# A change to a kernel

A Trainium2 kernel in raw Bass. Each change is traced through the code before it is run; then its result is given, and at the end why.

## The inputs

From the reference program:

~~~python
D_MODEL = 1024
BATCH = 1
SEQ = 512
DEPTH = 2
N_A_LAYERS = DEPTH // 2
N_B_LAYERS = DEPTH - N_A_LAYERS
EPS = 1e-5
N_MOD = 9
D_FF = 2816
FFN_HALF = 0.5
SSM_EXPAND = 2
D_INNER = SSM_EXPAND * D_MODEL
SSM_HEADDIM = 64
SSM_HEADS = D_INNER // SSM_HEADDIM
SSM_GROUPS = 8
SSM_STATE = 128
CONV_WIDTH = 4
CHUNK = 128
CONV_DIM = D_INNER + 2 * SSM_GROUPS * SSM_STATE
IN_PROJ_DIM = D_INNER + CONV_DIM + SSM_HEADS
ATT_HEADS = 16
KV_HEADS = 4
HEAD_DIM = 64
WINDOW = 128
kernel_name = "yoco_mamba2_swa_sink_macaron_adaln"
_drawn_inputs = setup_inputs
def setup_inputs(seed: int = 0) -> dict:
    key = jax.random.key(seed)
    ks = jax.random.split(key, 32)
    f32 = jnp.float32
    nrm = lambda k, shape, s: jax.random.normal(k, shape, f32) * s
    D = D_MODEL
    dt0 = jnp.exp(jax.random.uniform(ks[10], (N_A_LAYERS, SSM_HEADS), f32,
                                     np.log(1e-3), np.log(1e-1)))
    dt_bias = dt0 + jnp.log(-jnp.expm1(-dt0))
    return {
        "x": nrm(ks[0], (BATCH, SEQ, D), 1.0),
        "c": nrm(ks[1], (BATCH, D), 1.0),
        "ffn_norm_w": 1.0 + nrm(ks[2], (DEPTH, 2, D), 0.02),
        "ffn_w_gu": nrm(ks[3], (DEPTH, 2, D, 2 * D_FF), D ** -0.5),
        "ffn_w_down": nrm(ks[4], (DEPTH, 2, D_FF, D), D_FF ** -0.5),
        "mod_w": nrm(ks[5], (DEPTH, D, N_MOD * D), 0.5 * D ** -0.5),
        "mod_b": nrm(ks[6], (DEPTH, N_MOD * D), 0.02),
        "mix_norm_w": 1.0 + nrm(ks[7], (DEPTH, D), 0.02),
        "ssm_w_in": nrm(ks[8], (N_A_LAYERS, D, IN_PROJ_DIM), D ** -0.5),
        "ssm_conv_w": nrm(ks[9], (N_A_LAYERS, CONV_WIDTH, CONV_DIM), CONV_WIDTH ** -0.5),
        "ssm_conv_b": nrm(ks[11], (N_A_LAYERS, CONV_DIM), 0.02),
        "ssm_dt_bias": dt_bias,
        "ssm_a_log": jnp.log(jax.random.uniform(ks[12], (N_A_LAYERS, SSM_HEADS), f32, 1.0, 16.0)),
        "ssm_d": 1.0 + nrm(ks[13], (N_A_LAYERS, SSM_HEADS), 0.1),
        "ssm_norm_w": 1.0 + nrm(ks[14], (N_A_LAYERS, D_INNER), 0.02),
        "ssm_w_out": nrm(ks[15], (N_A_LAYERS, D_INNER, D), D_INNER ** -0.5),
        "kv_norm_w": 1.0 + nrm(ks[16], (D,), 0.02),
        "kv_mod_w": nrm(ks[17], (D, 2 * D), 0.5 * D ** -0.5),
        "kv_mod_b": nrm(ks[18], (2 * D,), 0.02),
        "w_kv": nrm(ks[19], (D, 2 * KV_HEADS * HEAD_DIM), D ** -0.5),
        "b_kv": nrm(ks[20], (2 * KV_HEADS * HEAD_DIM,), 0.02),
        "attn_w_q": nrm(ks[21], (N_B_LAYERS, D, ATT_HEADS * HEAD_DIM), D ** -0.5),
        "attn_b_q": nrm(ks[22], (N_B_LAYERS, ATT_HEADS * HEAD_DIM), 0.02),
        "attn_sinks": nrm(ks[23], (N_B_LAYERS, ATT_HEADS), 0.5),
        "attn_w_o": nrm(ks[24], (N_B_LAYERS, ATT_HEADS * HEAD_DIM, D), (ATT_HEADS * HEAD_DIM) ** -0.5),
        "attn_b_o": nrm(ks[25], (N_B_LAYERS, D), 0.02),
        "final_norm_w": 1.0 + nrm(ks[26], (D,), 0.02),
    }
def setup_inputs(seed=0):
    import zlib
    import numpy as np
    out = dict(_drawn_inputs(seed))
    spreads = {}
    factors = {'ffn_norm_w': 8.0,
     'mix_norm_w': 6.58,
     'ssm_conv_b': 21.217,
     'ssm_d': 200.0,
     'ssm_norm_w': 26.613,
     'kv_norm_w': 21.356,
     'kv_mod_b': 8.0,
     'b_kv': 64.0,
     'attn_b_q': 8.0,
     'attn_sinks': 200.0,
     'attn_b_o': 64.0,
     'final_norm_w': 23.397}
    for name, (base, spread) in spreads.items():
        noise = np.random.default_rng([zlib.crc32(name.encode()), seed]).standard_normal(out[name].shape)
        drawn = base * np.exp(spread * noise) if base else spread * noise
        out[name] = __import__('jax').numpy.asarray(drawn.astype(out[name].dtype))
    for name, factor in factors.items():
        out[name] = (out[name] * factor).astype(out[name].dtype)
    return out
~~~

## The kernel

This version passes the check below. Parts that the changes do not touch are left out, as marked.

~~~python
from contextlib import ExitStack
import concourse.bass as bass
from concourse import mybir
F32 = mybir.dt.float32
F32R = mybir.dt.float32r
ALU = mybir.AluOpType
ACT = mybir.ActivationFunctionType
AX = mybir.AxisListType
P = 128
D = 1024
T = 512
DT = D // P
FF = 2816
FT = FF // P
DIN = 2048
HEADS, GROUPS, HPG, HDIM = 32, 8, 4, 64
NCH = T // P
# ... lines 18 to 20 left out
RING = 4
ONE = 1
SLAB = 8 * P
GU_SLABS = 2 * FT
DOWN_SPJ = 3
FFN_SLABS = GU_SLABS + DOWN_SPJ * DT
IN_SLABS = 6 * GROUPS
OUT_SLABS = 2 * DT
KV_SLABS = 4
Q_SLABS = DT
O_SLABS = DT
S_FFN0 = 0
S_IN = S_FFN0 + FFN_SLABS
S_OUT = S_IN + IN_SLABS
S_FFN1 = S_OUT + OUT_SLABS
S_KV = S_FFN1 + FFN_SLABS
S_FFN2 = S_KV + KV_SLABS
S_Q = S_FFN2 + FFN_SLABS
S_O = S_Q + Q_SLABS
# ... lines 40 to 42 left out
 M_SH1B, M_SC1B, M_G1B, M_SHMB, M_SCMB, M_GMB, M_SH2B, M_SC2B, M_G2B) = range(20)
NMOD = 20
# ... lines 45 to 48 left out
COLS = {}
# ... lines 50 to 53 left out
    COLS[_name] = (_at, _at + _n)
    _at += _n
NCOLS = _at
# ... lines 57 to 61 left out
def trunk(nc, w_stream, w_mod, w_dt, x_in, c_in, cols_in, ssm_cols_in, ssm_rows_in, att_rows_in, out):
    ctx = ExitStack()
    with ctx:
        def sem(name):
            return ctx.enter_context(nc.semaphore(name))
# ... lines 67 to 69 left out
        eps = sb(ctx, "eps", [P, 1])
        spare = sb(ctx, "spare", [P, 17])
        cols = sb(ctx, "cols", [P, NCOLS])
        mod = sb(ctx, "mod", [P, NMOD, DT])
        scale_col = sb(ctx, "scale_col", [P, DT])
# ... lines 75 to 78 left out
        h_hi = sb(ctx, "h_hi", [P, DT, T], F32R)
        h_lo = sb(ctx, "h_lo", [P, DT, T], F32R)
# ... lines 81 to 83 left out
        tmp = sb(ctx, "tmp", [P, 2, T])
        sumsq = sb(ctx, "sumsq", [P, T])
        rstd = sb(ctx, "rstd", [P, T])
# ... lines 87 to 97 left out
        with ExitStack() as s:
            y_hi = sb(s, "y_hi", [P, 16, T], F32R)
            y_lo = sb(s, "y_lo", [P, 16, T], F32R)
# ... lines 101 to 109 left out
                after = sb(r, "after", [P, P])
# ... lines 111 to 130 left out
        with ExitStack() as s:
            k_all = sb(s, "k_all", [P, 2, T])
            v_all = sb(s, "v_all", [P, NCH, KV * HDIM])
            with ExitStack() as r:
                sb(r, "gap", [P, 2 * D])
                hkv_hi = sb(r, "hkv_hi", [P, DT, T], F32R)
                hkv_lo = sb(r, "hkv_lo", [P, DT, T], F32R)
            q_all = sb(s, "q_all", [P, DT, T])
            q_cur = sb(s, "q_cur", [P, 2, T])
            o_hi = sb(s, "o_hi", [P, DT, T], F32R)
            o_lo = sb(s, "o_lo", [P, DT, T], F32R)
# ... lines 142 to 150 left out
        bank = [ctx.enter_context(nc.psum_tensor(f"bank{i}", [P, T], F32)) for i in range(8)]
        raw_loaded = [sem(f"raw_loaded{i}") for i in range(RING)]
        w_hi, w_lo, slab_used = sem("w_hi"), sem("w_lo"), sem("slab_used")
# ... lines 154 to 164 left out
        t_ready, h_hi_ready, h_lo_ready = sem("t_ready"), sem("h_hi_ready"), sem("h_lo_ready")
        silu_done, a_ready, a_hi_ready, a_lo_ready = (
            sem("silu_done"), sem("a_ready"), sem("a_hi_ready"), sem("a_lo_ready"))
        out_ready, out_stored = sem("out_ready"), sem("out_stored")
        block = ctx.enter_context(nc.Block())
        def load_slab(sp, n, slot):
            sp.wait_ge(w_lo, n - RING + 1)
            sp.dma_start(raw[:, slot, :], w_stream[n]).then_inc(raw_loaded[slot], 16)
        def prep_hi(act, b4, l, width=SLAB):
            s = l % RING
            act.wait_ge(raw_loaded[s], 16 * (b4 + l // RING) + 16)
            act.wait_ge(slab_used, 4 * b4 + l + 1)
            nc.scalar.activation(w_hi_sb[:, s, 0:width], raw[:, s, 0:width], ACT.Copy).then_inc(w_hi, 1)
        def prep_lo(dve, b4, l, width=SLAB):
            s = l % RING
            dve.wait_ge(w_hi, 4 * b4 + l + 1)
            nc.vector.tensor_tensor(w_lo_sb[:, s, 0:width], raw[:, s, 0:width], w_hi_sb[:, s, 0:width],
                                    ALU.subtract).then_inc(w_lo, 1)
# ... lines 183 to 186 left out
        def use_slab(pe, b4, l, ps, m_hi, m_lo, k0=0, tiles=8, ktiles=8, ready=None):
            s = l % RING
            pe.wait_ge(w_lo, 4 * b4 + l + 1)
            for k in range(tiles):
                if ready is not None:
                    ready(k0 + k)
                w = slice(k * P, (k + 1) * P)
                mm = product3(ps, w_hi_sb[:, s, w], w_lo_sb[:, s, w], m_hi[:, k0 + k, :], m_lo[:, k0 + k, :],
                              k0 + k == 0, k0 + k == ktiles - 1)
            mm.then_inc(slab_used, 1)
        half = (slice(0, T // 2), slice(T // 2, T))
        h_before = (0, 8, 24, 40, 56, 64, 80)
        def x_before(st):
# ... lines 200 to 207 stand in the diff
                for q in range(2):
                    s = l + q
                    if k == 0:
                        pe.wait_ge(w_lo, 4 * b4 + s + 1)
                    mm = product3(banks[q][:, half[hf]], w_hi_sb[:, s, w], w_lo_sb[:, s, w],
                                  m_hi[:, k, half[hf]], m_lo[:, k, half[hf]], k == 0, k == 7)
                    if k == 7 and hf == 1:
                        mm.then_inc(slab_used, 1)
        def use_pair(pe, b4, l, banks, m_hi, m_lo, ready=None):
            for k in range(8):
# ... lines 218 to 220 left out
                for q in range(2):
                    s = (l + q) % RING
                    if k == 0:
                        pe.wait_ge(w_lo, 4 * b4 + l + q + 1)
                    mm = product3(banks[q][:, :], w_hi_sb[:, s, w], w_lo_sb[:, s, w], m_hi[:, k, :], m_lo[:, k, :],
                                  k == 0, k == 7)
                    if k == 7:
                        mm.then_inc(slab_used, 1)
# ... lines 229 to 237 left out
        def mod_collect(dve, v):
            dve.wait_ge(mod_step, 8 * v + 8)
            b = cols[:, COLS["modb"][0]:COLS["modb"][1]].rearrange("p (v j) -> p v j", j=DT)
            nc.vector.tensor_tensor(mod[:, v, :], mod[:, v, :], b[:, v, :], ALU.add).then_inc(mod_col, 1)
        def load_mod(sp, m, slot, first=False):
            if not first:
                sp.wait_ge(mod_step, m - 1)
            sp.dma_start(mod_raw[:, slot, :], w_mod[m]).then_inc(mod_loaded[slot], 16)
        def square(act, st, j):
            act.wait_ge(x_ready, x_before(st) + j + 1)
            nc.scalar.activation(tmp[:, 0, :], x[:, j, :], ACT.Square).then_inc(sq_ready, 1)
        def square_half(act, st, hf):
            act.wait_ge(x_ready, x_before(st) + 8 + hf)
            nc.scalar.activation(tmp[:, 0, half[hf]], x[:, DT - 1, half[hf]], ACT.Square).then_inc(sq_ready, 1)
        def clear_sum(dve):
            nc.vector.memset(sumsq[:, :], 0.0)
            nc.vector.memset(tmp[:, 0, :], 0.0).then_inc(ss_step, 1)
        def add_square(dve, st, j):
            dve.wait_ge(sq_ready, ONE + x_before(st) + j)
            dve.wait_ge(ss_step, 9 * (st - 1) + j + 1)
            nc.vector.tensor_tensor(sumsq[:, :], sumsq[:, :], tmp[:, 0, :], ALU.add).then_inc(ss_step, 1)
        def stat_tensor(pe, st, hf):
            pe.wait_ge(ss_step, 9 * st)
            if hf == 1:
                pe.wait_ge(rs_step, rs_before(st) + 1)
            nc.tensor.matmul(bank[6][:, half[hf]], ones[:, :], sumsq[:, half[hf]], start=True, stop=False)
            pe.wait_ge(sq_ready, ONE + x_before(st) + 8 + hf)
            nc.tensor.matmul(bank[6][:, half[hf]], ones[:, :], tmp[:, 0, half[hf]], start=False,
                             stop=True).then_inc(stat_done, 1)
# ... lines 267 to 273 stand in the diff
            nc.scalar.activation(rstd[:, at], rstd[:, at], ACT.Exp, scale=-0.5).then_inc(rs_step, 1)
# ... lines 275 to 292 stand in the diff
                if between is not None:
                    between(j)
            rest(DT - 1)
        def norm_scalar(act, hs, sh, hi, hf=None, between=None):
            at = slice(0, T) if hf is None else half[hf]
# ... lines 298 to 327 stand in the diff
            nc.vector.scalar_tensor_tensor(x[:, DT - 1, half[hf]], ps[:, half[hf]], gate, x[:, DT - 1, half[hf]],
                                           ALU.mult, ALU.add).then_inc(x_ready, 1)
        def widths(l, spj):
            return 6 * P if spj == DOWN_SPJ and l % spj == spj - 1 else SLAB
        def last_tile_tensor(pe, n, spj, ps, m_hi, m_lo, ktiles, st, stat_after):
            for hf in range(2):
                for s in range(spj):
                    r = (n + s) % RING
                    if hf == 0:
                        pe.wait_ge(w_lo, n + s + 1)
                    for k in range(8 * s, min(8 * s + 8, ktiles)):
                        w = slice((k - 8 * s) * P, (k - 8 * s + 1) * P)
                        mm = product3(ps[hf][:, half[hf]], w_hi_sb[:, r, w], w_lo_sb[:, r, w],
                                      m_hi[:, k, half[hf]], m_lo[:, k, half[hf]], k == 0, k == ktiles - 1)
                        if hf == 1 and k == stat_after:
                            stat_tensor(pe, st, 0)
                    if hf == 1:
                        mm.then_inc(slab_used, 1)
                if hf == 0:
                    mm.then_inc(half_done, 1)
        def project_tensor(pe, n0, ktiles, spj, m_hi, m_lo, ready, st, stat_after):
            for j in range(DT - 1):
                if spj == 1 and j > 1:
                    pe.wait_ge(x_ready, x_before(st) + j - 1)
                for s in range(spj):
                    use_slab(pe, n0 // 4, j * spj + s, bank[4 + j % 2][:, :], m_hi, m_lo, 8 * s,
                             min(8, ktiles - 8 * s), ktiles, ready if j == 0 else None)
# ... lines 355 to 392 stand in the diff
                        mod_block(dve, v, k)
                    if j % 2 == 1:
                        mod_collect(dve, v)
                add_square(dve, st, j)
                if j < DT - 1:
                    dve.wait_ge(slab_used, RING + n0 + (j + 1) * spj)
                    nc.vector.scalar_tensor_tensor(x[:, j, :], bank[4 + j % 2][:, :], gate(j), x[:, j, :],
                                                   ALU.mult, ALU.add).then_inc(x_ready, 1)
# ... lines 401 to 408 stand in the diff
            turns = FT // 2
            if mod0 is None:
                if halved:
                    turn(0, None, 0, True)
# ... lines 413 to 422 left out
        def down_mod(mod0):
            return None if mod0 is None else mod0 + MOD_GU
        def ffn_tensor(pe, k, n0, hs, st, mod0=None, halved=False):
            def turn(i, v, part, first=False):
                b4 = n0 // 4 + i
                ready = lambda j: pe.wait_ge(h_lo_ready, h_before[hs] + j + 1)
# ... lines 429 to 444 stand in the diff
                def preps(u):
                    prep_hi(act, b4, 2 * u + 2)
                    prep_hi(act, b4, 2 * u + 3)
                def leave(u):
                    f = 2 * i + u
                    act.wait_ge(slab_used, RING + 4 * b4 + 2 * u + 1)
                    act.wait_ge(a_ready, ONE + FT * k + f)
                    nc.scalar.activation(tmp[:, 0, :], bank[2 * u][:, :], ACT.Silu).then_inc(silu_done, 1)
                    act.wait_ge(a_ready, ONE + FT * k + f + 1)
                    nc.scalar.activation(a_hi[:, f, :], tmp[:, 1, :],
                                         ACT.Copy).then_inc(a_hi_ready, 1)
                if first:
                    preps(1)
                    leave(0)
                    leave(1)
                else:
                    preps(0)
# ... lines 462 to 467 stand in the diff
            def turn(i, v, part, first=False):
                b4 = n0 // 4 + i
                def blocks(u):
                    if v is not None:
                        for q in range(2):
                            mod_block(dve, v, 4 * part + 2 * u + q)
                def preps(u, with_blocks):
                    for q in range(2):
                        if with_blocks and v is not None:
                            mod_block(dve, v, 4 * part + 2 * u + q)
                        prep_lo(dve, b4, 2 * u + 2 + q)
                def leave(u):
                    f = 2 * i + u
                    dve.wait_ge(silu_done, FT * k + f + 1)
                    dve.wait_ge(slab_used, RING + 4 * b4 + 2 * u + 2)
                    dve.wait_ge(a_lo_ready, ONE + FT * k + f)
                    nc.vector.tensor_tensor(tmp[:, 1, :], tmp[:, 0, :], bank[2 * u + 1][:, :],
                                            ALU.mult).then_inc(a_ready, 1)
                    dve.wait_ge(a_hi_ready, FT * k + f + 1)
                    nc.vector.tensor_tensor(a_lo[:, f, :], tmp[:, 1, :], a_hi[:, f, :],
                                            ALU.subtract).then_inc(a_lo_ready, 1)
                if first:
# ... lines 490 to 497 stand in the diff
                    preps(1, True)
                    leave(1)
                if part == 1:
# ... lines 501 to 503 left out
            nc.vector.tensor_scalar(gate_col[:, :], mod[:, g, :], 0.5, None, ALU.mult).then_inc(col_step, 1)
            dve.wait_ge(col_step, cols_before + 1)
            project_vector(dve, n0 + GU_SLABS, DOWN_SPJ, lambda j: gate_col[:, j:j + 1], st, last, down_mod(mod0))
# ... lines 507 to 521 left out
        def scan_a_tensor(pe, g, pp, c):
# ... lines 523 to 529 left out
            for n, (tri, ready) in enumerate(((after_r, seg_ready), (ones_r, sum_ready))):
# ... lines 531 to 533 left out
                mm.then_inc(ready, 1)
# ... lines 535 to 547 left out
            mm.then_inc(y_done, 1)
            if c < NCH - 1:
                nc.tensor.matmul(bank[7][:, 0:HPG * HDIM], b_tok[:, :], x_dec[:, :, :].rearrange("p h d -> p (h d)"),
                                 start=True, stop=True).then_inc(st_done, 1)
# ... lines 552 to 559 stand in the diff
            for k in range(DT):
                mm = product3(bank[4][0:HEADS, :], wdt_hi[:, k, :], wdt_lo[:, k, :], h_hi[:, k, :], h_lo[:, k, :],
                              k == 0, k == DT - 1)
            mm.then_inc(dtp_done, 1)
            pe.wait_ge(soft_act, 1)
            pe.wait_ge(ssm_consts, 6)
            for c in range(NCH):
                mm = nc.tensor.transpose(bank[5][:, c * HEADS:(c + 1) * HEADS], rstd[0:HEADS, chunk[c]],
# ... lines 568 to 573 left out
            def group(i, pp, last=False):
                g = 2 * i + pp
                b4 = n4 + 1 + 3 * i
# ... lines 577 to 587 left out
                for c in range(NCH):
                    if c and not last:
                        slab(c + 1)
                    if c in (1, 2) and last:
                        pe.wait_ge(z_read, 2 * g + c)
                        pe.wait_ge(y_lo_ready, ONE + 8)
# ... lines 594 to 608 left out
            for j in range(2):
                use_slab(pe, S_OUT // 4, 2 + j, bank[j][:, :], y_hi, y_lo, 8, 8, 16,
                         lambda f: pe.wait_ge(y_lo_ready, ONE + f + 1))
            for j in range(2, DT - 1):
                pe.wait_ge(x_ready, x_before(2) + j - 1)
# ... lines 614 to 620 stand in the diff
            return v[:, g, t, tap:tap + 1]
        def conv_tile(pp, t):
            return xs[:, pp, t, :] if t < 2 else bc[:, pp, t - 2, :]
        def conv_scalar(act, g, pp, t, used, ps):
            act.wait_ge(slab_used, used)
            nc.scalar.activation(conv_tile(pp, t), ps, ACT.Identity, bias=conv_cols(g, t, 4),
# ... lines 627 to 639 left out
        def ssm_scalar(act):
            n4 = S_IN // 4
# ... lines 642 to 648 left out
            nc.scalar.activation(rstd[0:HEADS, :], bank[4][0:HEADS, :], ACT.Copy).then_inc(soft_act, 1)
# ... lines 650 to 661 left out
            def group(i, pp, last=False):
                g = 2 * i + pp
                b4 = n4 + 1 + 3 * i
                used = RING + 4 * b4 + 6 * pp
                def z_copy(t):
                    act.wait_ge(slab_used, used + t + 1)
                    if t == 0:
                        act.wait_ge(gstat_done, ONE + g)
# ... lines 670 to 694 left out
                for t in range(2):
                    act.wait_ge(gate_step, 4 * g + 2 * t + 2)
                    nc.scalar.activation(zs[:, t, :], tmp[:, t, :], ACT.Square).then_inc(gsq_ready, 1)
# ... lines 698 to 700 left out
                act.wait_ge(gstat_done, ONE + g + 1)
# ... lines 702 to 704 left out
                nc.scalar.activation(rstd[:, :], rstd[:, :], ACT.Exp, scale=-0.5).then_inc(grs_step, 1)
                for t in range(2):
                    act.wait_ge(yn_ready, 2 * g + t + 1)
                    nc.scalar.activation(y_hi[:, 2 * g + t, :], tmp[:, t, :], ACT.Copy).then_inc(y_hi_ready, 1)
# ... lines 709 to 723 left out
        def ssm_vector(dve):
            n4 = S_IN // 4
# ... lines 726 to 739 left out
            bias = ssm_rows[:, 0:HEADS].unsqueeze(1).broadcast_to([P, NCH, HEADS])
# ... lines 741 to 776 left out
            def group(i, pp, last=False):
                g = 2 * i + pp
                b4 = n4 + 1 + 3 * i
# ... lines 780 to 831 left out
                dve.wait_ge(y_lo_ready, ONE + 2 * g)
                for t in range(2):
# ... lines 834 to 837 left out
                    nc.vector.tensor_tensor(tmp[:, t, :], tmp[:, t, :], zs[:, t, :], ALU.mult).then_inc(gate_step, 1)
# ... lines 839 to 842 left out
                for t in range(2):
                    dve.wait_ge(gate_step, 4 * g + 2 * t + 2)
                    nc.vector.scalar_tensor_tensor(tmp[:, t, :], tmp[:, t, :],
                                                   ssm_cols[:, bass.ds(2 * g + (SSM_CONV + 16 + t), 1)],
                                                   rstd[:, :], ALU.mult, ALU.mult).then_inc(yn_ready, 1)
# ... lines 848 to 857 left out
            dve.wait_ge(y_lo_ready, ONE + 16)
            clear_sum(dve)
            for j in range(DT):
# ... lines 861 to 866 left out
                if j < DT - 1:
                    dve.wait_ge(slab_used, RING + S_OUT + (3 + j if j < 2 else 2 * j + 2))
                    nc.vector.scalar_tensor_tensor(x[:, j, :], bank[j % 2][:, :], mod[:, M_GMA, j:j + 1], x[:, j, :],
                                                   ALU.mult, ALU.add).then_inc(x_ready, 1)
                else:
                    dve.wait_ge(half_done, 2)
                    update_half(dve, bank[1], mod[:, M_GMA, j:j + 1], 0)
        k_ready, v_ready = sem("k_ready"), sem("v_ready")
        def kv_tensor(pe):
# ... lines 876 to 884 stand in the diff
                    for k in range(DT):
                        w = slice(k * P, (k + 1) * P)
                        mm = product3(bank[2 + hf][:, o], hkv_hi[:, k, chunk[c]], hkv_lo[:, k, chunk[c]],
                                      w_hi_sb[:, 2:4, w], w_lo_sb[:, 2:4, w], k == 0, k == DT - 1)
# ... lines 889 to 908 stand in the diff
                                        att_rows[:, 0:KV * HDIM].unsqueeze(1).broadcast_to([P, 2, KV * HDIM]),
                                        ALU.add).then_inc(v_ready, 1)
        att_consts, bq_ready, q_ready, gb_step = sem("att_consts"), sem("bq_ready"), sem("q_ready"), sem("gb_step")
# ... lines 912 to 914 left out
        pt_ready, o_done, o_hi_ready, o_lo_ready = (
            sem("pt_ready"), sem("o_done"), sem("o_hi_ready"), sem("o_lo_ready"))
        def att_tensor(pe):
# ... lines 918 to 926 stand in the diff
            pe.wait_ge(att_consts, 6)
            def scores(kt, n):
                tt, half = n // 2, n % 2
# ... lines 930 to 932 left out
                if half == 0:
                    pe.wait_ge(q_cur_ready, 4 * kt + tt + 1)
                pe.wait_ge(masked, ONE + 2 * (u - 1 if n > 1 else 8 * kt))
# ... lines 936 to 942 left out
            def turn(kt, n):
                half = n % 2
# ... lines 945 to 953 left out
            def values(kt, n):
                tt, half = n // 2, n % 2
# ... lines 956 to 959 left out
                if half == 0:
                    pe.wait_ge(o_lo_ready, ONE + 4 * kt + max(tt - 1, 0))
# ... lines 962 to 968 left out
            with pe.Fori(0, 2) as kt:
                for n in range(3):
                    scores(kt, n)
                for n in range(8):
                    turn(kt, n)
# ... lines 974 to 980 stand in the diff
                if u < 3:
                    prep_hi(act, S_Q // 4, 2 * u + 4)
                    prep_hi(act, S_Q // 4, 2 * u + 5)
                for t in range(2 * u, 2 * u + 2):
                    act.wait_ge(slab_used, RING + S_Q + t + 1)
                    nc.scalar.activation(q_all[:, t, :], bank[t % 4][:, :], ACT.Identity,
                                         bias=bq8[:, t:t + 1], scale=HDIM ** -0.5).then_inc(q_ready, 1)
            act.wait_ge(q_ready, ONE + 8)
            def copy_q(kt, tt):
                if tt >= 2:
                    act.wait_ge(scored, ONE + 2 * (8 * kt + 2 * tt - 2))
                else:
                    act.wait_ge(scored, ONE + 16 * kt)
# ... lines 994 to 1002 left out
            def turned(kt, n):
                lo = P if n % 2 == 0 else 0
                for ab in range(2):
                    act.wait_ge(probs_turned, 2 * (8 * kt + n) + ab + 1)
                    nc.scalar.activation(probs_t[:, ab, :, :].rearrange("p n q -> p (n q)")[:, lo:],
                                         bank[4 + ab][:, lo:], ACT.Copy).then_inc(pt_ready, 1)
            def output_hi(kt, tt):
                act.wait_ge(o_done, ONE + 8 * kt + 2 * tt + 2)
                nc.scalar.activation(o_hi[:, 4 * kt + tt, :], bank[6 + tt % 2][:, :], ACT.Copy).then_inc(o_hi_ready, 1)
# ... lines 1012 to 1026 left out
        def att_vector(dve):
            b = COLS["b_q"][0]
            nc.vector.tensor_scalar(bq8[:, :], cols[:, b:b + DT], HDIM ** -0.5, None, ALU.mult).then_inc(bq_ready, 1)
            nc.vector.tensor_tensor(gb_o[:, :], mod[:, M_GMB, :], col("b_o"), ALU.mult).then_inc(gb_step, 1)
# ... lines 1031 to 1036 left out
            dve.wait_ge(k_ready, 2)
            dve.wait_ge(v_ready, 2)
            def pads(kt):
                for ab in range(2):
                    half = slice(ab * HDIM, (ab + 1) * HDIM)
                    nc.vector.tensor_copy(k_pad[half, ab, P:], k_all[half, kt, :]).then_inc(pad_ready, 1)
                dve.wait_ge(o_done, ONE + 8 * kt)
                v = v_all[:, :, :].rearrange("p c (k d) -> p c k d", k=2)
                for ab in range(2):
                    half = slice(ab * HDIM, (ab + 1) * HDIM)
                    op = nc.vector.tensor_copy(v_pad[:, :, ab, half], v[:, :, kt, half])
                op.then_inc(pad_ready, 1)
            def mask_and_max(kt, n):
                tt, half = n // 2, n % 2
# ... lines 1051 to 1054 left out
                for ab in range(2):
                    dve.wait_ge(scored, ONE + 2 * u + ab + 1)
                    nc.vector.tensor_tensor(probs[:, n % 3, 2 * ab:2 * ab + 2, :],
                                            bank[2 * half + ab][:, :].rearrange("p (b k) -> p b k", b=2),
                                            mask[:, half, :, :], ALU.add).then_inc(masked, 1)
                dve.wait_ge(masked, ONE + 2 * u + 2)
# ... lines 1061 to 1082 left out
            def output_lo(kt, tt):
                dve.wait_ge(o_hi_ready, 4 * kt + tt + 1)
                nc.vector.tensor_tensor(o_lo[:, 4 * kt + tt, :], bank[6 + tt % 2][:, :], o_hi[:, 4 * kt + tt, :],
                                        ALU.subtract).then_inc(o_lo_ready, 1)
# ... lines 1087 to 1104 left out
        def _(sp):
            sp.dma_start(c_row[:, :], c_in.partition_broadcast(P)).then_inc(c_loaded, 16)
            for m in range(8 * MOD_FIRST):
                sp.dma_start(first_mod[:, m, :], w_mod[m]).then_inc(first_loaded[m], 16)
                if m == 1:
                    sp.dma_start(cols[:, :], cols_in).then_inc(in_loaded, 16)
                    sp.dma_start(x[:, :, :].rearrange("p j t -> p (j t)"), x_in).then_inc(x_loaded, 16)
                if m == 10:
                    for n in range(2):
                        sp.dma_start(raw[:, n, :], w_stream[n]).then_inc(raw_loaded[n], 16)
            for n in range(2, RING):
                sp.dma_start(raw[:, n, :], w_stream[n]).then_inc(raw_loaded[n], 16)
            for m in range(2):
                load_mod(sp, 8 * MOD_FIRST + m, m, first=True)
            for n in (4, 5):
                load_slab(sp, n, n % RING)
            def slabs_and_mods(n0, m0):
# ... lines 1122 to 1130 stand in the diff
                def down_turn(i, last):
                    for jj in range(4):
                        for q in range(3 if jj % 2 else 5):
                            k = 8 * (jj // 2) + 5 * (jj % 2) + q
                            if not last or k < 14:
                                load_mod(sp, 16 * i + (m0 + 8 * MOD_GU + k), k % 2)
                            if q < DOWN_SPJ:
                                l = n0 + GU_SLABS + DOWN_SPJ * jj + q
# ... lines 1139 to 1149 left out
            sp.wait_ge(slab_used, RING + S_IN)
            sp.dma_start(ssm_cols[:, :], ssm_cols_in).then_inc(ssm_loaded, 16)
            sp.dma_start(wdt[:, :, :].rearrange("p k h -> p (k h)"), w_dt).then_inc(ssm_loaded, 16)
            sp.dma_start(ssm_rows[:, :], ssm_rows_in.partition_broadcast(P)).then_inc(ssm_loaded, 16)
            slabs(S_IN + 6, S_FFN1 + 6)
            sp.wait_ge(slab_used, RING + S_FFN1)
# ... lines 1156 to 1158 left out
            sp.wait_ge(mod_step, 8 * NMOD)
            sp.dma_start(att_rows[:, :], att_rows_in.partition_broadcast(P)).then_inc(att_loaded, 16)
            slabs(S_KV + 6, SLABS)
            for j in range(4, DT + 1, 4):
                sp.wait_ge(out_ready, j)
                sp.dma_start(out[:, j - 4:j, half[0]], x[:, j - 4:j, half[0]]).then_inc(out_stored, 16)
            for j in range(2, DT + 1, 2):
                sp.wait_ge(out_ready, DT + j)
                sp.dma_start(out[:, j - 2:j, half[1]], x[:, j - 2:j, half[1]]).then_inc(out_stored, 16)
            sp.wait_ge(out_stored, 16 * 6)
        @block.gpsimd
        def _(pool):
            nc.gpsimd.memset(ones[:, :], 1.0).then_inc(slab_used, RING)
            nc.gpsimd.memset(eps[:, :], EPS).then_inc(consts, 1)
            for n, starts_at_one in enumerate((sq_ready, a_ready, a_lo_ready, y_lo_ready, gstat_done, q_ready, scored, masked,
                                               o_done, o_lo_ready)):
                nc.gpsimd.memset(spare[:, n:n + 1], 0.0).then_inc(starts_at_one, 1)
            pool.wait_ge(slab_used, RING + S_IN)
            pool.wait_ge(a_lo_ready, ONE + FT)
# ... lines 1178 to 1186 left out
            pool.wait_ge(slab_used, RING + S_Q)
# ... lines 1188 to 1203 left out
        def _(act):
# ... lines 1205 to 1209 left out
            act.wait_ge(consts, 1)
            rstd_scalar(act, 0)
            prep_hi(act, 0, 0)
            prep_hi(act, 0, 1)
# ... lines 1214 to 1227 stand in the diff
            rstd_scalar(act, 6, 0)
            square_half(act, 6, 1)
            rstd_scalar(act, 6, 1)
        @block.vector
        def _(dve):
            dve.wait_ge(c_ready, 1)
            for v in range(MOD_FIRST):
# ... lines 1235 to 1238 left out
                else:
                    prep_lo(dve, 0, 0)
                    prep_lo(dve, 0, 1)
                mod_collect(dve, v)
            dve.wait_ge(mod_col, 2)
            columns_vector(dve, 1, M_SC1A, col("nw_ffn0"))
            norm_vector(dve, 0, 0, M_SH1A, h_hi, h_lo)
# ... lines 1246 to 1262 stand in the diff
            ffn_vector(dve, 3, S_FFN3, M_G2B, 6, None, 10, halved=True, last=True)
            w = COLS["nw_final"][0]
            for hf in range(2):
                dve.wait_ge(rs_step, rs_before(6) + 2 * hf + 2)
                for j in range(DT):
                    nc.vector.scalar_tensor_tensor(x[:, j, half[hf]], x[:, j, half[hf]], cols[:, w + j:w + j + 1],
                                                   rstd[:, half[hf]], ALU.mult, ALU.mult).then_inc(out_ready, 1)
                    if hf == 0 and j == 3:
                        dve.wait_ge(slab_used, RING + SLABS)
                        update_half(dve, bank[7], gate, 1)
        @block.tensor
        def _(pe):
            pe.wait_ge(slab_used, RING)
# ... lines 1276 to 1287 left out
def lay_out(i):
# ... lines 1289 to 1323 left out
    cols = np.concatenate([columns(v) for v in (
# ... lines 1325 to 1349 left out
~~~

## The check

Each version is built for the chip and then run in the instruction-level simulator with its race detector on. The run must end, and the outputs must be finite and agree with the reference within bounds. A version can fail by a data race, a semaphore race, a deadlock, NaN or inf, wrong values, a read of memory that it has not written, or a refusal by the build. The simulator fills memory that was never written with NaN and refuses most reads of bytes that still belong to an earlier tile.

## Change 1, to the kernel above

~~~diff
--- before.py
+++ after.py
@@ -200,8 +200,10 @@
             return 9 * (st - 1)
         def rs_before(st):
             return 4 * st - 2 if st else 0
-        def use_pair_half(pe, b4, l, banks, m_hi, m_lo, hf, ready=None):
+        def use_pair_half(pe, b4, l, banks, m_hi, m_lo, hf, ready=None, stat=None):
             for k in range(8):
+                if k == 6 and stat is not None:
+                    stat_tensor(pe, stat, 1)
                 if ready is not None:
                     ready(8 * hf + k)
                 w = slice(k * P, (k + 1) * P)
@@ -267,7 +269,6 @@
         def rstd_scalar(act, st, hf=None):
             at = slice(0, T) if hf is None else half[hf]
             done = 2 * (hf or 0) + rs_before(st)
-            nc.scalar.activation(spare[:, 10 + st:11 + st], eps[:, 0:1], ACT.Ln)
             act.wait_ge(stat_done, done // 2 + 1)
             nc.scalar.activation(rstd[:, at], bank[6][:, at], ACT.Ln, bias=eps[:, 0:1], scale=1.0 / D).then_inc(rs_step, 1)
             act.wait_ge(rs_step, done + 1)
@@ -275,18 +276,23 @@
         def columns_vector(dve, count, sc, w):
             nc.vector.scalar_tensor_tensor(scale_col[:, :], mod[:, sc, :], 1.0, w, ALU.add, ALU.mult).then_inc(col_step, 1)
             dve.wait_ge(col_step, count)
+        def norm_tile(j, hf):
+            if hf is None:
+                return tmp[:, j % 2, :]
+            return (tmp[:, 0, half[0]], tmp[:, 1, half[0]], tmp[:, 1, half[1]])[j % 3]
         def norm_vector(dve, st, hs, sh, hi, lo, hf=None, between=None):
             at = slice(0, T) if hf is None else half[hf]
             h0 = h_before[hs] + 8 * (hf or 0)
+            depth = 2 if hf is None else 3
             def rest(j):
                 dve.wait_ge(h_hi_ready, h0 + j + 1)
-                nc.vector.scalar_tensor_tensor(lo[:, j, at], tmp[:, j % 2, at], mod[:, sh, j:j + 1], hi[:, j, at],
+                nc.vector.scalar_tensor_tensor(lo[:, j, at], norm_tile(j, hf), mod[:, sh, j:j + 1], hi[:, j, at],
                                                ALU.add, ALU.subtract).then_inc(h_lo_ready, 1)
             dve.wait_ge(rs_step, rs_before(st) + (4 if hf == 1 or hf is None and st else 2))
             for j in range(DT):
-                if h0 + j > 1:
-                    dve.wait_ge(h_lo_ready, h0 + j - 1)
-                nc.vector.scalar_tensor_tensor(tmp[:, j % 2, at], x[:, j, at], scale_col[:, j:j + 1], rstd[:, at],
+                if h0 + j >= depth:
+                    dve.wait_ge(h_lo_ready, h0 + max(j - depth + 1, 0))
+                nc.vector.scalar_tensor_tensor(norm_tile(j, hf), x[:, j, at], scale_col[:, j:j + 1], rstd[:, at],
                                                ALU.mult, ALU.mult).then_inc(t_ready, 1)
                 if j:
                     rest(j - 1)
@@ -298,30 +304,31 @@
             h0 = h_before[hs] + 8 * (hf or 0)
             for j in range(DT):
                 act.wait_ge(t_ready, h0 + j + 1)
-                nc.scalar.activation(hi[:, j, at], tmp[:, j % 2, at], ACT.Identity, bias=mod[:, sh, j:j + 1],
+                nc.scalar.activation(hi[:, j, at], norm_tile(j, hf), ACT.Identity, bias=mod[:, sh, j:j + 1],
                                      ).then_inc(h_hi_ready, 1)
                 if between is not None:
                     between(j)
-        def turn_over_scalar(act, st, hs, sh, hi, n1):
+        def turn_over_scalar(act, st, hs, sh, hi, n1, late=False):
             def between(j):
-                if j == 1:
-                    prep_hi(act, n1 // 4, 2)
+                if j == 0 and late:
+                    prep_hi(act, n1 // 4, 1)
                 if j == 4:
                     square_half(act, st, 1)
-                if j == 6:
-                    prep_hi(act, n1 // 4, 3)
+                if j in (5, 6):
+                    prep_hi(act, n1 // 4, j - 3)
             rstd_scalar(act, st, 0)
             norm_scalar(act, hs, sh, hi, 0, between)
             rstd_scalar(act, st, 1)
             norm_scalar(act, hs, sh, hi, 1)
-        def turn_over_vector(dve, st, hs, sh, hi, lo, n1, gate):
+        def turn_over_vector(dve, st, hs, sh, hi, lo, n1, gate, late=False):
             def between(j):
-                if j == 2:
-                    prep_lo(dve, n1 // 4, 2)
+                if j == 2 and late:
+                    prep_lo(dve, n1 // 4, 1)
                 if j == 4:
                     dve.wait_ge(slab_used, RING + n1)
                     update_half(dve, bank[7], gate, 1)
             norm_vector(dve, st, hs, sh, hi, lo, 0, between)
+            prep_lo(dve, n1 // 4, 2)
             prep_lo(dve, n1 // 4, 3)
             norm_vector(dve, st, hs, sh, hi, lo, 1)
         def update_half(dve, ps, gate, hf):
@@ -355,38 +362,35 @@
             if spj == 1:
                 pe.wait_ge(x_ready, x_before(st) + DT - 2)
             last_tile_tensor(pe, n0 + spj * (DT - 1), spj, (bank[5], bank[7]), m_hi, m_lo, ktiles, st, stat_after)
+        def log_exp_tables():
+            nc.scalar.preload_act_table_set("natural_log_exp_and_others")
+        def silu_tables():
+            nc.scalar.preload_act_table_set("silu_and_others")
         def project_scalar(act, n0, spj, st, last=False):
+            log_exp_tables()
             for j in range(DT):
-                late = []
                 for s in range(spj):
                     l = j * spj + s + 2
                     if last and l >= DT * spj:
                         continue
-                    if j == DT - 1 and l >= spj * j + RING:
-                        late.append(l)
-                    else:
+                    if j < DT - 1 or l < spj * j + RING:
                         prep_hi(act, n0 // 4, l, widths(l, spj))
                 if j < DT - 1:
                     square(act, st, j)
                 else:
                     square_half(act, st, 0)
-                for l in late:
-                    prep_hi(act, n0 // 4, l, SLAB)
         def project_vector(dve, n0, spj, gate, st, last=False, mod0=None):
             clear_sum(dve)
             for j in range(DT):
                 v = None if mod0 is None else mod0 + j // 2
                 at = 5 * (j % 2)
-                late = []
                 for s in range(spj):
                     if v is not None:
                         mod_block(dve, v, at + s)
                     l = j * spj + s + 2
                     if last and l >= DT * spj:
                         continue
-                    if j == DT - 1 and l >= spj * j + RING:
-                        late.append(l)
-                    else:
+                    if j < DT - 1 or l < spj * j + RING:
                         prep_lo(dve, n0 // 4, l, widths(l, spj))
                 if v is not None:
                     for k in range(at + spj, 8 if j % 2 else 5):
@@ -401,8 +405,6 @@
                 else:
                     dve.wait_ge(half_done, st)
                     update_half(dve, bank[5], gate(j), 0)
-                for l in late:
-                    prep_lo(dve, n0 // 4, l, SLAB)
             if mod0 is not None:
                 dve.wait_ge(mod_col, mod0 + MOD_DOWN)
         def ffn_turns(eng, mod0, turn, halved):
@@ -429,16 +431,15 @@
                 if first:
                     for hf in range(2):
                         for u in range(2):
-                            use_pair_half(pe, b4, 2 * u, bank[2 * u:2 * u + 2], h_hi, h_lo, hf, ready if u == 0 else None)
-                            if hf == 0 and u == 0:
-                                stat_tensor(pe, st - 1, 1)
+                            use_pair_half(pe, b4, 2 * u, bank[2 * u:2 * u + 2], h_hi, h_lo, hf,
+                                          ready if u == 0 else None, st - 1 if hf == u == 0 else None)
                     pe.wait_ge(a_ready, ONE + FT * k + 1)
                     return
                 for u in range(2):
                     use_pair(pe, b4, 2 * u, bank[2 * u:2 * u + 2], h_hi, h_lo, ready if u == 0 and not halved else None)
             ffn_turns(pe, mod0, turn, halved)
             project_tensor(pe, n0 + GU_SLABS, FT, DOWN_SPJ, a_hi, a_lo,
-                           lambda f: pe.wait_ge(a_lo_ready, ONE + FT * k + f + 1), st, 7)
+                           lambda f: pe.wait_ge(a_lo_ready, ONE + FT * k + f + 1), st, 3)
         def ffn_scalar(act, k, n0, st, mod0=None, halved=False, last=False):
             def turn(i, v, part, first=False):
                 b4 = n0 // 4 + i
@@ -462,6 +463,7 @@
                     leave(0)
                     preps(1)
                     leave(1)
+            silu_tables()
             ffn_turns(act, mod0, turn, halved)
             project_scalar(act, n0 + GU_SLABS, DOWN_SPJ, st, last)
         def ffn_vector(dve, k, n0, g, st, mod0, cols_before, halved=False, last=False):
@@ -490,8 +492,8 @@
                     preps(1, False)
                     leave(0)
                     blocks(0)
+                    leave(1)
                     blocks(1)
-                    leave(1)
                 else:
                     preps(0, True)
                     leave(0)
@@ -552,8 +554,7 @@
         def ssm_tensor(pe):
             n4 = S_IN // 4
             ready = lambda j: pe.wait_ge(h_lo_ready, h_before[1] + j + 1)
-            use_pair_half(pe, n4, 0, bank[0:2], h_hi, h_lo, 0, ready)
-            stat_tensor(pe, 1, 1)
+            use_pair_half(pe, n4, 0, bank[0:2], h_hi, h_lo, 0, ready, 1)
             use_pair_half(pe, n4, 2, bank[2:4], h_hi, h_lo, 0)
             use_pair_half(pe, n4, 0, bank[0:2], h_hi, h_lo, 1, ready)
             pe.wait_ge(wdt_split, 2)
@@ -614,7 +615,7 @@
                 for part in range(2):
                     use_slab(pe, S_OUT // 4, 2 * j + part, bank[j % 2][:, :], y_hi, y_lo, 8 * part, 8, 16)
             pe.wait_ge(x_ready, x_before(2) + DT - 2)
-            last_tile_tensor(pe, S_OUT + 2 * (DT - 1), 2, (bank[1], bank[7]), y_hi, y_lo, 16, 2, 7)
+            last_tile_tensor(pe, S_OUT + 2 * (DT - 1), 2, (bank[1], bank[7]), y_hi, y_lo, 16, 2, 3)
         SOFT_A = 17
         def conv_cols(g, t, tap):
             v = ssm_cols[:, 0:SSM_CONV].rearrange("p (g t k) -> p g t k", g=GROUPS, t=4)
@@ -876,9 +877,8 @@
             n4 = S_KV // 4
             ready = lambda j: pe.wait_ge(h_lo_ready, h_before[3] + j + 1)
             for hf in range(2):
-                use_pair_half(pe, n4, 0, bank[0:2], hkv_hi, hkv_lo, hf, ready)
+                use_pair_half(pe, n4, 0, bank[0:2], hkv_hi, hkv_lo, hf, ready, 3 if hf == 0 else None)
                 if hf == 0:
-                    stat_tensor(pe, 3, 1)
                     pe.wait_ge(w_lo, 4 * n4 + 4)
                 for c in range(2 * hf, 2 * hf + 2):
                     o = slice((c - 2 * hf) * 2 * P, (c - 2 * hf + 1) * 2 * P)
@@ -889,20 +889,21 @@
             mm.then_inc(slab_used, 2)
         def kv_scalar(act):
             n4 = S_KV // 4
-            norm_scalar(act, 4, M_SH1B, h_hi)
-            for l in range(2):
-                act.wait_ge(slab_used, RING + S_KV + l + 1)
-                b = COLS["b_k"][0] + l
-                nc.scalar.activation(k_all[:, l, :], bank[l][:, :], ACT.Identity, bias=cols[:, b:b + 1]).then_inc(k_ready, 1)
-            prep_hi(act, n4, 4)
-            prep_hi(act, n4, 5)
+            def between(j):
+                if j == 4:
+                    for l in range(2):
+                        act.wait_ge(slab_used, RING + S_KV + l + 1)
+                        b = COLS["b_k"][0] + l
+                        nc.scalar.activation(k_all[:, l, :], bank[l][:, :], ACT.Identity,
+                                             bias=cols[:, b:b + 1]).then_inc(k_ready, 1)
+                if j in (4, 5):
+                    prep_hi(act, n4, j)
+            norm_scalar(act, 4, M_SH1B, h_hi, None, between)
         def kv_vector(dve):
             n4 = S_KV // 4
             columns_vector(dve, 7, M_SC1B, col("nw_ffn2"))
-            norm_vector(dve, 3, 4, M_SH1B, h_hi, h_lo)
+            norm_vector(dve, 3, 4, M_SH1B, h_hi, h_lo, None, lambda j: prep_lo(dve, n4, j) if j in (4, 5) else None)
             dve.wait_ge(att_loaded, 16)
-            for l in range(2, 4):
-                prep_lo(dve, n4, l + 2)
             dve.wait_ge(slab_used, RING + S_KV + 4)
             for l in range(2):
                 nc.vector.tensor_tensor(v_all[:, 2 * l:2 * l + 2, :], bank[2 + l][:, :].rearrange("p (c d) -> p c d", c=2),
@@ -918,9 +919,8 @@
             ready = lambda j: pe.wait_ge(h_lo_ready, h_before[5] + j + 1)
             for hf in range(2):
                 for u in range(2):
-                    use_pair_half(pe, S_Q // 4, 2 * u, bank[2 * u:2 * u + 2], h_hi, h_lo, hf, ready if u == 0 else None)
-                    if hf == 0 and u == 0:
-                        stat_tensor(pe, 4, 1)
+                    use_pair_half(pe, S_Q // 4, 2 * u, bank[2 * u:2 * u + 2], h_hi, h_lo, hf,
+                                  ready if u == 0 else None, 4 if hf == u == 0 else None)
             for u in range(2):
                 pe.wait_ge(q_ready, ONE + 2 * u + 2)
                 use_pair(pe, S_Q // 4 + 1, 2 * u, bank[2 * u:2 * u + 2], h_hi, h_lo)
@@ -974,7 +974,7 @@
                     if n + 3 < 8:
                         scores(kt, n + 3)
                     values(kt, n)
-            project_tensor(pe, S_O, 8, 1, o_hi, o_lo, lambda f: pe.wait_ge(o_lo_ready, ONE + f + 1), 5, 4)
+            project_tensor(pe, S_O, 8, 1, o_hi, o_lo, lambda f: pe.wait_ge(o_lo_ready, ONE + f + 1), 5, 3)
         def att_scalar(act):
             act.wait_ge(bq_ready, 1)
             for u in range(4):
@@ -1122,9 +1122,9 @@
                 def gu_turn(i, blocks):
                     for u in range(2):
                         for q in range(2):
+                            load_slab(sp, 4 * i + (n0 + 2 * u + q), (n0 + 2 * u + q) % RING)
                             if blocks:
                                 load_mod(sp, 4 * i + (m0 + 2 * u + q), q)
-                            load_slab(sp, 4 * i + (n0 + 2 * u + q), (n0 + 2 * u + q) % RING)
                 with sp.Fori(0, 2 * MOD_GU) as i:
                     gu_turn(i, True)
                 gu_turn(2 * MOD_GU, False)
@@ -1214,14 +1214,14 @@
             act.wait_ge(mod_col, 2)
             norm_scalar(act, 0, M_SH1A, h_hi)
             ffn_scalar(act, 0, S_FFN0, 1, mods0)
-            turn_over_scalar(act, 1, 1, M_SHMA, h_hi, S_IN)
+            turn_over_scalar(act, 1, 1, M_SHMA, h_hi, S_IN, late=True)
             ssm_scalar(act)
             turn_over_scalar(act, 2, 2, M_SH2A, h_hi, S_FFN1)
             ffn_scalar(act, 1, S_FFN1, 3, mods1, halved=True)
-            turn_over_scalar(act, 3, 3, M_KVSH, hkv_hi, S_KV)
+            turn_over_scalar(act, 3, 3, M_KVSH, hkv_hi, S_KV, late=True)
             kv_scalar(act)
             ffn_scalar(act, 2, S_FFN2, 4)
-            turn_over_scalar(act, 4, 5, M_SHMB, h_hi, S_Q)
+            turn_over_scalar(act, 4, 5, M_SHMB, h_hi, S_Q, late=True)
             att_scalar(act)
             turn_over_scalar(act, 5, 6, M_SH2B, h_hi, S_FFN3)
             ffn_scalar(act, 3, S_FFN3, 6, halved=True, last=True)
@@ -1246,17 +1246,17 @@
             ffn_vector(dve, 0, S_FFN0, M_G1A, 1, mods0, 1)
             columns_vector(dve, 3, M_SCMA, col("nw_mix0"))
             gate = gate_col[:, DT - 1:DT]
-            turn_over_vector(dve, 1, 1, M_SHMA, h_hi, h_lo, S_IN, gate)
+            turn_over_vector(dve, 1, 1, M_SHMA, h_hi, h_lo, S_IN, gate, late=True)
             ssm_vector(dve)
             columns_vector(dve, 4, M_SC2A, col("nw_ffn1"))
             turn_over_vector(dve, 2, 2, M_SH2A, h_hi, h_lo, S_FFN1, mod[:, M_GMA, DT - 1:DT])
             ffn_vector(dve, 1, S_FFN1, M_G2A, 3, mods1, 4, halved=True)
             columns_vector(dve, 6, M_KVSC, col("nw_kv"))
-            turn_over_vector(dve, 3, 3, M_KVSH, hkv_hi, hkv_lo, S_KV, gate)
+            turn_over_vector(dve, 3, 3, M_KVSH, hkv_hi, hkv_lo, S_KV, gate, late=True)
             kv_vector(dve)
             ffn_vector(dve, 2, S_FFN2, M_G1B, 4, None, 7)
             columns_vector(dve, 9, M_SCMB, col("nw_mix1"))
-            turn_over_vector(dve, 4, 5, M_SHMB, h_hi, h_lo, S_Q, gate)
+            turn_over_vector(dve, 4, 5, M_SHMB, h_hi, h_lo, S_Q, gate, late=True)
             att_vector(dve)
             columns_vector(dve, 10, M_SC2B, col("nw_ffn3"))
             turn_over_vector(dve, 5, 6, M_SH2B, h_hi, h_lo, S_FFN3, mod[:, M_GMB, DT - 1:DT])
~~~

### Trace

1. The hunks, in order:
- `use_pair_half` gains `stat`, which calls `stat_tensor(pe, stat, 1)` at k = 6 (bank[6], `stat_done`).
- `rstd_scalar` loses its dummy Ln into `spare`.
- `norm_tile` is new. Halved norms rotate three half tiles of `tmp`, and their waits use `depth`.
- `turn_over_*` move the preps and gain `late`.
- `project_scalar`/`project_vector` drop the late preps and call `log_exp_tables()`. `ffn_scalar` calls `silu_tables()`.
- `stat_after` becomes 3 in all three callers.
- In `ffn_vector`, `leave(1)` goes ahead of `blocks(1)`.
- The halved FFN, SSM, KV and Q pass `stat` into the pair.
- `kv_scalar`/`kv_vector` put the K evacuation and preps 4 and 5 inside the norm.
- `gu_turn` loads a slab before its mod block.
- The main streams pass `late=True` at turn-overs 1, 3 and 4.

2. Bases: FFN_SLABS = 44 + 24 = 68, so S_IN = 68, S_OUT = 116, S_FFN1 = 132, S_KV = 200, S_FFN2 = 204, S_Q = 272, S_O = 280, S_FFN3 = 288. All are multiples of 4.

3. Is some `tmp` tile overwritten while still needed? A halved tile j uses (0,half0), (1,half0), (1,half1) by j % 3. For hs = 1, hf = 0, h0 = 8:
- j = 0, 1, 2 wait `h_lo_ready` ≥ 8.
- j = 3 waits 9, which is `rest(0)`, the last reader of the same tile.
- j = 7 waits 14, which is `rest(5)`, for the tile of j = 4 (released at 13).

The correct need is rest(j-3), a count of h0 + j - 2, so the j = 7 figure should be h0 + 5 = 13, released by rest(4), and `h0 + max(j - depth + 1, 0)` gives exactly 13. The 14 above was a slip. ScalarE's read is covered because `rest` waits `h_hi_ready`. With hf None, depth 2 gives h0 + j - 1, which is rest(j-2).

4. Does the half-1 square collide with these tiles? `square_half(act, st, 1)` writes (0,half1), and no halved tile is there. PE reads it in `stat_tensor`. (0,half0), read by the half-0 stat, is first rewritten after `dve.wait_ge(rs_step, rs_before(st) + 2)`, which follows `stat_done`. In the hf = 1 norm, j = 0 waits h_lo ≥ h0, so every half-0 tile has been released. The next ScalarE writer, the silu of `leave(0)`, waits `slab_used` from a PE pair that waited for all 16 h_lo counts.

5. Which slabs does the removed `late` list leave unprepared?
- spj = 3, j = 7: l = 23, 24, 25 against spj*j + RING = 25. So 23 and 24 are prepared and 25 (next block's slab 1) is skipped.
- spj = 1: l = 9 against 11, prepared.
- SSM's output projection has its own loop, whose prep lines are left out but unchanged.

Turn-overs 1, 3 and 4 follow FFN0, FFN1 and FFN2 and carry `late=True`. Turn-overs 2 and 5 follow SSM and attention and do not need it. FFN3 has `last`, so 24 and 25 are skipped anyway. Each slab is prepared once, in the order 0, 1, 2, 3, so the `w_hi` and `w_lo` counts stay aligned.

6. Can the late prep block? ScalarE at j = 0 waits `slab_used` ≥ n1 + 2, i.e. RING + n1 - 2, incremented after s = 0 of half 1 in `last_tile_tensor`. PE is past the half-0 stat by then, since ScalarE has already completed `rstd_scalar(act, st, 0)`. Raw slab 25 needs `w_lo` of slab 21, long done. At j = 5 the wait is n1 + 3 and at j = 6 n1 + 4, both met by the same tile. VectorE's `prep_lo` of slab 1 at j = 2 waits for that ScalarE prep, which needs only t_ready of tile 0. No cycle.

7. Stat inside the pair. PE passes h_lo counts 1 to 6, then waits `sq_ready` for the half-1 square. VectorE makes the update at j = 4 after `slab_used` ≥ RING + n1, which PE incremented before starting the pair. ScalarE squares at its own j = 4. Neither needs PE beyond that. `rs_step` ≥ rs_before + 1 means the half-0 Ln has read bank[6]. The PSUM page says `first_mm` clears bits over the whole bank, not data, and half 0 is already consumed. The pair accumulates in banks 0 and 1, so the interruption does not touch its bits.

8. `stat_after` = 3: PE at half 1, k = 3 waits the half-0 square. That needs VectorE's `update_half` after `half_done`, already incremented. VectorE's earlier preps 23 and 24 need slabs 19 and 20 released, before the last tile. No later PE work is required.

9. KV. At j = 4 ScalarE waits RING + S_KV + 1 and + 2 = 205 and 206, incremented by the hf = 1 pair on hkv, whose h_lo counts are complete. `prep_hi(4)` waits 205, `prep_hi(5)` 206. VectorE issues t4, then `rest(3)`, then in `between` waits for w_hi of slab 4; ScalarE has t4 and needs nothing more from VectorE. Could FFN2 overwrite banks 0 and 1 before K is read? PE needs w_lo 205, which needs `prep_hi(4)`, behind both reads on ScalarE, whose queue the Trainium skill (PSUM page) calls strict FIFO. Banks 2 and 3 need slabs 2 and 3 of FFN2, prepared by VectorE after the V read. V weights sit in slots 2 and 3, while slabs 4 and 5 land in 0 and 1. h_hi/h_lo are separate from hkv.

10. `gu_turn`. The start values passed to it are left out; slabs up to 5 and two mod blocks are preloaded. SP then issues slab 6 (w_lo ≥ 3), mod 2 (mod 0 done), slab 7, mod 3. A steady VectorE turn is mod 0, lo 2, mod 1, lo 3, then mod 2: slab 6's condition is met before mod 2 is wanted. Middle: slab 8 needs lo 4, mod 4 comes a turn later. Halved first turn: lo 2 and 3 predate it, lo 4 and 5 use loaded slabs, blocks stay in order 0, 1, 2, 3. `leave(1)` earlier needs only silu and PE counts. The stream drains.

11. Operands. Tiles are [P, 256] throughout; Identity and `scalar_tensor_tensor` stay in SBUF. Removing the dummy Ln removes no increment; `act.wait_ge(consts, 1)` remains. `preload_act_table_set` writes no tensor. The activation page names `natural_log_exp_and_others`; the Trainium skill does not say whether `silu_and_others` exists or how the builder treats the call. That residual risk is a refusal, with no printed line showing one.

12. Weighing: no count, tile or queue order breaks. The riskiest access is the half-1 square into `tmp[:, 0, half[1]]` beside the rotating tiles, closed by the tuple in `norm_tile` leaving that quarter out. The forecast is a pass, with a build refusal over the table calls as the main alternative.

Verdict before the run: it passes the check (chance of passing: 83 in 100).

### Result

The version passed the check.

## Why change 1 passed

A near version failed with a data race:

~~~text
PsumBankConflict: PSUM bank conflict (core 0): Activation READ(bank0) and the earlier PE WRITE(bank0) both use PSUM bank 0, partitions 0-31, and nothing orders them: the earlier instruction is PE instruction #5846 and engine Activation is only synchronized with PE instructions through #5789.
Prior Instruction I-10403 :  PE Matmult out=[dt.float32@bank0_set:[[512, 128], [1, 512]]] in=[dt.float32r@h_hi_set+512:[[4096, 128], [1, 512]], dt.float32r@w_lo_sb_set+128:[[4096, 128], [1, 128]]] start_tensor_calc=False stop_tensor_calc=False tile_size=(128, 128) tile_position=(0, 0) 
[cut]
~~~

From that version to this one:

~~~diff
--- before.py
+++ after.py
@@ -890,9 +890,14 @@
         def kv_scalar(act):
             n4 = S_KV // 4
-            norm_scalar(act, 4, M_SH1B, h_hi, None, lambda j: prep_hi(act, n4, j) if j in (4, 5) else None)
-            for l in range(2):
-                act.wait_ge(slab_used, RING + S_KV + l + 1)
-                b = COLS["b_k"][0] + l
-                nc.scalar.activation(k_all[:, l, :], bank[l][:, :], ACT.Identity, bias=cols[:, b:b + 1]).then_inc(k_ready, 1)
+            def between(j):
+                if j == 4:
+                    for l in range(2):
+                        act.wait_ge(slab_used, RING + S_KV + l + 1)
+                        b = COLS["b_k"][0] + l
+                        nc.scalar.activation(k_all[:, l, :], bank[l][:, :], ACT.Identity,
+                                             bias=cols[:, b:b + 1]).then_inc(k_ready, 1)
+                if j in (4, 5):
+                    prep_hi(act, n4, j)
+            norm_scalar(act, 4, M_SH1B, h_hi, None, between)
         def kv_vector(dve):
             n4 = S_KV // 4
~~~

The easiest break was bank[0] at the step from KV to FFN2. The K pairs, one per half, leave K in bank[0] and bank[1], and FFN2's first `use_pair` writes those banks too. PE's gates there are `pe.wait_ge(w_lo, 4 * b4 + l + q + 1)`, 205 for bank 0, and the h_lo counts. Neither names the K read.

The order comes from ScalarE. At j == 4 `between` first issues both `k_all` activations, after `slab_used` 205 and 206, and only then `prep_hi(act, n4, j)`. VectorE's `prep_lo` waits on that w_hi, and PE on its w_lo, so PE's write follows the reads.

The near version ran `prep_hi` for 4 and 5 inside the norm and read K after it. Slab 4 could then reach PE before K was read. The message shows this: Activation READ(bank0) against a PE matmul whose inputs are `h_hi_set` and `w_lo_sb_set`, that is FFN2's pair, with ScalarE synchronized with PE only through #5789 and the write at #5846.

The rule, from the message and the PSUM page, is that two engines on one bank and quadrant must be ordered. The simulator pass does not settle the chip.

The trace in hindsight. The forecast was right. Step 9 decided it: "PE needs w_lo 205, which needs `prep_hi(4)`, behind both reads on ScalarE" is the order the near version lacked.

False words: step 6, "needs only t_ready of tile 0"; `prep_hi` also waits `raw_loaded` and `slab_used`. Step 10, "needs only silu and PE counts"; `leave` also waits `a_lo_ready` and `a_hi_ready`. Step 11, "Tiles are [P, 256] throughout"; with hf None, as in `kv_scalar`, `norm_tile` returns `tmp[:, j % 2, :]`, 512 wide. Step 11's "stay in SBUF" also leaves out the moved K activations, Identity reads of `bank[l]` in PSUM. Step 1 has `project_vector` call `log_exp_tables()`; only `project_scalar` does. Step 4's last sentence holds only where a halved FFN follows, at turn-overs 2 and 5: FFN2's pair waits for the 8 counts from `h_before[4]`, and after turn-overs 1 and 4 no FFN comes next. Step 3's 14 was corrected there to 13. None changes the verdict.

The result settles step 11's doubt: the build accepts both table calls. Step 5 (SSM preps) and step 10 (start values) rested partly on left-out lines.

To carry over. When weight preparation for the next block is moved earlier, check whether its semaphore was what kept the next matmul off a PSUM bank still to be read; if it was, the read must still be ordered before that matmul, for instance by issuing it before the preparation that releases that matmul, on the same engine (here ScalarE), or by a PE wait for the read's own increment (here `k_ready`).
